# A change to a kernel

A Trainium2 kernel in raw Bass. Each change is traced through the code before it is run; then its result is given, and at the end why.

## The inputs

From the reference program:

~~~python
D_MODEL = 1024
BATCH = 1
SEQ = 512
DEPTH = 2
DEC_BATCH = 8
DEC_SEQ = 16
PAST_LEN = 128
CHUNK = 64
Q_BLOCK = 128
N_EVEN = (DEPTH + 1) // 2
N_ODD = DEPTH // 2
D_FF = ((8 * D_MODEL // 3 + 127) // 128) * 128
EPS = 1e-6
NEG_INF = -1e30
LRU_W = D_MODEL // 2
LRU_BLOCKS = 8
LRU_BLOCK = LRU_W // LRU_BLOCKS
LRU_C = 8.0
CONV_W = 4
FOX_HEADS = 8
FOX_DH = (D_MODEL // 2) // FOX_HEADS
FOX_W = FOX_HEADS * FOX_DH
EVEN_MIX_W = LRU_W + FOX_W
EVEN_PROJ = 2 * LRU_W + 3 * FOX_W + FOX_HEADS
DIFF_HEADS = 8
DIFF_DH = D_MODEL // (2 * DIFF_HEADS)
DIFF_W = DIFF_HEADS * 2 * DIFF_DH
ROT_DIM = DIFF_DH // 4
ROPE_THETA = 500000.0
kernel_name = 'streaming_hybrid_rglru_fox_diffattn_step'
_drawn_inputs = setup_inputs
def setup_inputs(seed: int = 0) -> dict:
    key = jax.random.key(seed)
    ks = jax.random.split(key, 24)
    nrm = jax.random.normal
    f32 = jnp.float32
    u = jax.random.uniform(ks[18], (N_EVEN, LRU_W), f32, 0.9, 0.999)
    s = u ** (1.0 / LRU_C)
    return {
        'x_prompt': nrm(ks[0], (BATCH, SEQ, D_MODEL), f32),
        'x_sample': nrm(ks[1], (DEC_BATCH, DEC_SEQ, D_MODEL), f32),
        'cache_fox_k': nrm(ks[2], (N_EVEN, DEC_BATCH, PAST_LEN, FOX_HEADS, FOX_DH), f32),
        'cache_fox_v': nrm(ks[3], (N_EVEN, DEC_BATCH, PAST_LEN, FOX_HEADS, FOX_DH), f32),
        'cache_fox_logf': jax.nn.log_sigmoid(2.0 + 0.5 * nrm(ks[4], (N_EVEN, DEC_BATCH, PAST_LEN, FOX_HEADS), f32)),
        'state_lru_h': 0.5 * nrm(ks[5], (N_EVEN, DEC_BATCH, LRU_W), f32),
        'state_lru_conv': nrm(ks[6], (N_EVEN, DEC_BATCH, CONV_W - 1, LRU_W), f32),
        'cache_diff_k': nrm(ks[7], (N_ODD, DEC_BATCH, PAST_LEN, DIFF_HEADS, 2 * DIFF_DH), f32),
        'cache_diff_v': nrm(ks[8], (N_ODD, DEC_BATCH, PAST_LEN, DIFF_HEADS, 2 * DIFF_DH), f32),
        'norm_g': 1.0 + 0.05 * nrm(ks[9], (DEPTH, 6, D_MODEL), f32),
        'w_ffn_in': nrm(ks[10], (DEPTH, 2, D_MODEL, 2 * D_FF), f32) * D_MODEL ** -0.5,
        'w_ffn_out': nrm(ks[11], (DEPTH, 2, D_FF, D_MODEL), f32) * D_FF ** -0.5,
        'w_in_even': nrm(ks[12], (N_EVEN, D_MODEL, EVEN_PROJ), f32) * D_MODEL ** -0.5,
        'b_fox_f': 2.0 + 0.5 * nrm(ks[13], (N_EVEN, FOX_HEADS), f32),
        'lru_conv_w': nrm(ks[14], (N_EVEN, CONV_W, LRU_W), f32) * CONV_W ** -0.5,
        'lru_conv_b': 0.01 * nrm(ks[15], (N_EVEN, LRU_W), f32),
        'lru_w_gates': nrm(ks[16], (N_EVEN, LRU_BLOCKS, LRU_BLOCK, 2 * LRU_BLOCK), f32) * LRU_BLOCK ** -0.5,
        'lru_b_gates': 0.01 * nrm(ks[17], (N_EVEN, LRU_BLOCKS, 2 * LRU_BLOCK), f32),
        'lru_lambda': jnp.log(s) - jnp.log1p(-s),
        'w_out_even': nrm(ks[19], (N_EVEN, EVEN_MIX_W, D_MODEL), f32) * EVEN_MIX_W ** -0.5,
        'w_in_odd': nrm(ks[20], (N_ODD, D_MODEL, 3 * DIFF_W), f32) * D_MODEL ** -0.5,
        'diff_lambda': 0.1 * nrm(ks[21], (N_ODD, 4, DIFF_DH), f32),
        'diff_subln_g': 1.0 + 0.05 * nrm(ks[22], (N_ODD, 2 * DIFF_DH), f32),
        'w_out_odd': nrm(ks[23], (N_ODD, DIFF_W, D_MODEL), f32) * DIFF_W ** -0.5,
    }
def setup_inputs(seed=0):
    import zlib
    import numpy as np
    out = dict(_drawn_inputs(seed))
    spreads = {}
    factors = {'lru_b_gates': 8.0}
    for name, (base, spread) in spreads.items():
        noise = np.random.default_rng([zlib.crc32(name.encode()), seed]).standard_normal(out[name].shape)
        drawn = base * np.exp(spread * noise) if base else spread * noise
        out[name] = jnp.asarray(drawn.astype(out[name].dtype))
    for name, factor in factors.items():
        out[name] = (out[name] * factor).astype(out[name].dtype)
    return out
~~~

## The kernel

This version passes the check below. Parts that the changes do not touch are left out, as marked.

~~~python
from contextlib import ExitStack
import concourse.bass as bass
from concourse import mybir
F32 = mybir.dt.float32
F32R = mybir.dt.float32r
ACT = mybir.ActivationFunctionType
ALU = mybir.AluOpType
AX = mybir.AxisListType
P = 128
EPS = 1e-6
D = 1024
KD = D // P
SEQ = 512
NS, TS = 8, 16
PAST = 128
TOK = SEQ + NS * TS
NT = TOK // P
NP = SEQ // P
# ... lines 19 to 21 left out
LW = 512
CL = LW // P
NH = 8
# ... lines 25 to 28 left out
UW = UP + NS * US
# ... lines 30 to 34 left out
C_ID, C_UT, C_ONE, C_SL, C_NT, C_NC, C_UB = (i * P for i in (0, 1, 2, 5, 6, 7, 8))
# ... lines 36 to 55 left out
def build_trunk(nc, a, o):
    ctx = ExitStack()
    with ctx:
# ... lines 59 to 66 left out
        raw = sb("raw", [P, 4, D])
# ... lines 68 to 71 left out
        att = sb("att", [P, 3456])
# ... lines 73 to 75 left out
        small = sb("small", [P, 512])
        ps = ctx.enter_context(nc.psum_tensor("ps", [P, 8, 512], F32))
        psf = ps[:, :, :].rearrange("p b n -> p (b n)")
        def view(t, at, *dims):
            n = 1
            for d in dims:
                n *= d
            flat = t[:, at:at + n]
            if len(dims) == 1:
                return flat
            names = "abcd"[:len(dims)]
            return flat.rearrange("p (%s) -> p %s" % (" ".join(names), " ".join(names)),
                                  **{k: d for k, d in zip(names[1:], dims[1:])})
# ... lines 89 to 95 left out
        rmax, rneg, rsum, rinv = (view(small, 100 + 8 * i, 2, 4) for i in range(4))
# ... lines 97 to 103 left out
        ident = con[:, C_ID:C_ID + P]
# ... lines 105 to 123 left out
        t_mm, t_out = sem("t_mm"), sem("t_out")
        tr_mm, tr_out = sem("tr_mm"), sem("tr_out")
        rope_done, pairs_done = sem("rope_done"), sem("pairs_done")
# ... lines 127 to 133 left out
        cq_mm, cq_done = sem("cq_mm"), sem("cq_done")
# ... lines 135 to 139 left out
        lru_end = sem("lru_end")
# ... lines 141 to 143 left out
        kc_in = [sem("kc_in0"), sem("kc_in1")]
        vc_in = [sem("vc_in0"), sem("vc_in1")]
        lf_in = sem("lf_in")
        kt_mm, kt_done = sem("kt_mm"), sem("kt_done")
        qb_done, ssc_mm, smax_done, sp_done = sem("qb_done"), sem("ssc_mm"), sem("smax_done"), sem("sp_done")
        sa_done, sat_mm, sat_done = sem("sa_done"), sem("sat_mm"), sem("sat_done")
        so_mm, so_done, sot_mm, sot_done = sem("so_mm"), sem("so_done"), sem("sot_mm"), sem("sot_done")
        pn_mm, pn_done, sn_mm, sn_done = sem("pn_mm"), sem("pn_done"), sem("sn_mm"), sem("sn_done")
        lam_exp, lam_sum = sem("lam_exp"), sem("lam_sum")
        nc_mm, nc_done = sem("nc_mm"), sem("nc_done")
        qk_mm, s_read, s_ready, p_done, c_done = sem("qk_mm"), sem("s_read"), sem("s_ready"), sem("p_done"), sem("c_done")
        pt_mm, pt_done, pv_mm, o_done = sem("pt_mm"), sem("pt_done"), sem("pv_mm"), sem("o_done")
# ... lines 156 to 166 left out
        lfp = view(arena, at, NS, NH)
        prod = view(arena, at + 64, P)
        wf = sb("wf", [P, KD, 2 * NH], F32R)
        nlb = view(arena, at + 192, P)
        lfp_b = view(arena, at + 320, P)
        lgn = view(arena, at + 448, NT, NH)
        hl_rows = view(arena, at + 488, LW)
        prow = view(att, 0, LW)
        wf_raw = view(att, LW, KD, NH)
        lam_in = view(att, 576, 4, DH)
        lam_pr = view(att, 832, 2, DH)
        conv_u, gelu_g = kTE, qTE
        r_c, i_c, t_c = (view(att, TOK * i, TOK) for i in range(3))
        f_rows = att[0:2 * NH, 3 * TOK:4 * TOK]
        hl = view(scratch, LW, CL, P)
        vO = view(arena, 0, NT, D)
        qTO = view(arena, NT * D, KD, TOK)
        kTO = view(arena, 2 * NT * D, KD, TOK)
# ... lines 185 to 191 stand in the diff
        kts = [view(att, 1152 * i, KD, PAST + TS) for i in range(2)]
        qbd = view(att, 2304, D + P)
        s_sp = [view(att, 2944, 1, PAST + TS), gain[:, 1, 0:288].rearrange("p (m n) -> p m n", m=2)]
        s_sa = [att[:, 3088:3344], gain[:, 1, 288:544]]
        s_sat = [view(att, 2016, P), gain[:, 1, 544:672]]
        pn_flat = view(att, 0, NH * P)
        ones3 = con[:, C_ONE:C_ONE + 3 * P]
        pn_b = view(att, 0, NH, NS, TS)
        cosb = view(con, C_COS, NT, 8)
        sinb = view(con, C_SIN, NT, 8)
        def bank(b, n=512, at=0):
            return ps[:, b, at:at + n]
        def out_bank(n, t):
            return (5 * n + t) % 8
        def sp_unit(sp, u, it, src):
            if it is not None or u >= 4:
                sp.wait_ge(lo_done, (u - 3) + 4 * it if it is not None else u - 3)
            dst = raw[:, u % 4, 0:src.shape[-1]] if len(src.shape) == 2 else \
                raw[:, u % 4, :].rearrange("p (k n) -> p k n", n=P)
            sp.dma_start(dst, src).then_inc(raw_in[u % 4], 16)
        def sp_pairs(sp, name, w, stride, pairs):
            u0 = UNITS[name]
            wv = w.rearrange("(k p) n -> p k n", p=P)
            def some(c, it):
                for cc in range(2):
                    for which in range(2):
                        u = u0 + 2 * cc + which + 2 * c
                        if it is None:
                            src = wv[:, :, which * stride + (c + cc) * P:which * stride + (c + cc + 1) * P]
                        else:
                            src = wv[:, :, bass.ds(which * stride + cc * P + it * (2 * P), P)]
                        sp_unit(sp, u, it, src)
# ... lines 224 to 226 left out
        def sp_rows(sp, u0, w, blocks, rows):
            for b, c0 in enumerate(blocks):
                wb = w[:, c0:c0 + BW].rearrange("(k p) n -> p k n", p=P)
                full = rows // 4
                with sp.Fori(0, full, 1) as it:
                    for j in range(4):
                        u = u0 + b * rows + j
                        src = wb[:, bass.ds(it * 4 + j, 1), :].rearrange("p a n -> p (a n)")
                        sp_unit(sp, u, it, src)
# ... lines 236 to 241 left out
        def sp_caches(sp, odd):
            w = (1 + odd) * 512
            kc, vc = (a["cache_diff_k"], a["cache_diff_v"]) if odd else (a["cache_fox_k"], a["cache_fox_v"])
            for s in range(NS):
                if s == 0:
                    sp.wait_ge(lo_done, UNITS["OO"] if odd else UNITS["EO"])
                if s >= 2:
                    sp.wait_ge(kt_mm, NS * odd + s - 1)
                if odd:
                    for m in range(2):
                        sp.dma_start(raw[:, s % 2, m * BW:(m + 1) * BW].rearrange("p (h d) -> p h d", d=DH),
                                     kc[0, s][:, :, m * DH:(m + 1) * DH]).then_inc(kc_in[s % 2], 16)
                else:
                    sp.dma_start(raw[:, s % 2, 0:w], kc[0, s].rearrange("t h d -> t (h d)")).then_inc(kc_in[s % 2], 16)
                if s >= 2:
                    sp.wait_ge(so_mm, NS * odd + s - 1)
                sp.dma_start(raw[:, 2 + s % 2, 0:w], vc[0, s].rearrange("t h d -> t (h d)")).then_inc(vc_in[s % 2], 16)
            sp.wait_ge(so_mm, NS * (odd + 1))
        @block.sync
        def _(sp):
            for t in range(NT):
                src = a["x_prompt"][0, t * P:(t + 1) * P, :] if t < NP else \
                    a["x_sample"].rearrange("s t d -> (s t) d")
                sp.dma_start(x[:, t, :], src).then_inc(x_in, 16)
# ... lines 266 to 276 left out
            for t in range(NT):
                sp.wait_ge(x_done, 5 * 5 + t + 1)
                dst = o["y_prompt"][0, t * P:(t + 1) * P, :] if t < NP else \
                    o["y_sample"].rearrange("s t d -> (s t) d")
                sp.dma_start(dst, x[:, t, :]).then_inc(out_sem, 16)
            sp.wait_ge(out_sem, 16 * NT)
        def act_hi(act, u, it, n):
# ... lines 284 to 286 left out
            return nc.scalar.activation(w_hi[:, u % 2, 0:n], raw[:, u % 4, 0:n], ACT.Copy)
        def dve_lo(dve, u, it, n):
            dve.wait_ge(hi_done, u + 1 if it is None else (u + 1) + 4 * it)
            return nc.vector.tensor_tensor(w_lo[:, u % 2, 0:n], raw[:, u % 4, 0:n],
# ... lines 291 to 294 left out
        def act_hi_b(act, u, it, k):
            act_hi(act, u, it, BW)
            nc.scalar.activation(w_hi[:, u % 2, BW:SLOT], at_chunk(k, it), ACT.Copy).then_inc(hi_done, 1)
# ... lines 298 to 347 left out
        def dve_ffn(dve, f):
            u0, c0, b0 = UNITS["A%d" % f], CHUNKS["A%d" % f], UNITS["B%d" % f]
            def hidden_half(c, it, half):
# ... lines 351 to 353 left out
                dst = hid[:, c, at0:at0 + w] if it is None else \
                    hid[:, bass.ds(it * 2 + c, 1), at0:at0 + w].rearrange("p a n -> p (a n)")
                nc.vector.tensor_tensor(dst, silu[:, half, 0:w], bank(4 * (c % 2) + 2 + half, w),
# ... lines 357 to 390 left out
        def pe_pairs(pe, name, p, chunks):
            u0, c0 = UNITS[name], CHUNKS[name]
            def product(c, it, which, half):
# ... lines 394 to 399 left out
                dst = bank(4 * (c % 2) + 2 * which + half, w)
                for k in range(KD):
# ... lines 402 to 404 left out
                    nc.tensor.matmul(dst, wl, xh, start=(k == 0), stop=False)
                    nc.tensor.matmul(dst, wh, xl, start=False, stop=False)
                    mm = nc.tensor.matmul(dst, wh, xh, start=False, stop=(k == KD - 1))
# ... lines 408 to 424 left out
        def pe_row_unit(pe, u, it, k, lhs, banks, start, stop, before=None, done=None):
            pe.wait_ge(lo_done, reg(u + 1, it, 2))
            wh, wl = w_hi[:, u % 2, 0:BW], w_lo[:, u % 2, 0:BW]
            for t in range(NT):
# ... lines 429 to 431 left out
                dst = bank(banks[t])
                nc.tensor.matmul(dst, xl, wh, start=start, stop=False)
                nc.tensor.matmul(dst, xh, wl, start=False, stop=False)
                mm = nc.tensor.matmul(dst, xh, wh, start=False, stop=stop)
# ... lines 436 to 438 left out
        def pe_last_units(pe, u, k, lhs, banks):
            pe.wait_ge(lo_done, u + 2)
            for t in range(NT):
                dst = bank(banks[t])
                for j in range(2):
                    wh, wl = w_hi[:, (u + j) % 2, 0:BW], w_lo[:, (u + j) % 2, 0:BW]
                    xh, xl = lhs(u + j, k + j, t)
                    nc.tensor.matmul(dst, xl, wh, start=False, stop=False)
                    nc.tensor.matmul(dst, xh, wl, start=False, stop=False)
                    mm = nc.tensor.matmul(dst, xh, wh, start=False, stop=(j == 1))
# ... lines 449 to 477 left out
        def act_result(act, p, n, tiles=range(NT)):
            for t in tiles:
# ... lines 480 to 483 left out
                nc.scalar.activation(tok[:, t, n * BW:(n + 1) * BW], bank(out_bank(n, t)), ACT.Copy).then_inc(m_out, 1)
        last_square = []
        def act_norm(act, p, nxt=None):
# ... lines 487 to 490 left out
            def sq_m(t):
# ... lines 492 to 494 left out
                nc.scalar.activation(scratch[:, :], tok[:, t, :], ACT.Square,
                                     accum_out=ss_m[:, t:t + 1]).then_inc(ss_m_done, 1)
            def sq_x(t):
# ... lines 498 to 502 left out
                nc.scalar.activation(scratch[:, :], x[:, t, :], ACT.Square,
                                     accum_out=ss_x[:, t:t + 1]).then_inc(ss_x_done, 1)
# ... lines 505 to 515 left out
        def pool_norm(pool, p):
            def inv(t, src, dst, ready, count, done):
                pool.wait_ge(ready, count)
                nc.gpsimd.tensor_scalar(vtmp[:, t:t + 1], src[:, t:t + 1], 1.0 / D, EPS, ALU.mult, ALU.add).then_inc(gs, 1)
                pool_count[0] += 1
                pool.wait_ge(gs, pool_count[0])
                nc.gpsimd.tensor_tensor(dst[:, t:t + 1], vtmp[:, t:t + 1], nhalf, ALU.pow).then_inc(done, 1)
# ... lines 523 to 555 left out
        def pe_xt(pe, name, j, t, c0=0):
# ... lines 557 to 561 left out
            for c in range(c0, KD):
                mm = nc.tensor.transpose(psf[:, xt_bank(j) + c * P:xt_bank(j) + (c + 1) * P],
                                         tok[:, t, c * P:(c + 1) * P], ident)
            mm.then_inc(xt_ps, 1)
        def xt_src(j, c0):
            return psf[:, xt_bank(j) + c0 * P:xt_bank(j) + D].rearrange("p (c n) -> p c n", n=P)
        def act_xt(act, name, j, t, c0=0):
            i = XT[name] + j
            act.wait_ge(xt_ps, i + 1)
            nc.scalar.activation(xT_hi[:, c0:KD, t * P:(t + 1) * P], xt_src(j, c0), ACT.Copy).then_inc(xt_hi, 1)
# ... lines 572 to 599 left out
        def pe_blocks(pe, name, first, blocks, t0, start=None, between=None):
            def one(b, it):
                def free(t):
                    if start and it is None and b == 0:
                        start(t)
                    elif t0 or b or it is not None:
                        pe.wait_ge(t_out, reg(t0 + 5 * (b - 1) + t + 1, it, 5))
# ... lines 607 to 635 left out
        def act_block_out(act, name, b, dest, t0, scale):
            for t in range(NT):
# ... lines 638 to 641 left out
                nc.scalar.activation(dest(t), bank(t), ACT.Copy, scale=scale).then_inc(t_out, 1)
# ... lines 643 to 648 left out
        def pe_tr(pe, i, src):
            if i >= 2:
                pe.wait_ge(tr_out, i - 1)
            for c in range(4):
                mm = nc.tensor.transpose(bank(5 + i % 2, P, c * P), src[:, c * P:(c + 1) * P], ident)
# ... lines 654 to 660 left out
        def dve_pairs(dve, k):
            dve.wait_ge(rope_done, k + 1)
            nc.vector.tensor_copy(scratch[:, :].rearrange("p (m h d) -> p m h d", m=2, d=DH),
                                  tok[:, NP, :].rearrange("p (h m d) -> p m h d", m=2, d=DH)).then_inc(pairs_done, 1)
        def dve_tr(dve, i, dst):
            dve.wait_ge(tr_mm, i + 1)
            nc.vector.tensor_copy(dst, bank(5 + i % 2).rearrange("p (c n) -> p c n", n=P)).then_inc(tr_out, 1)
        def pe_mix_out(pe, name, p, y):
            for n in range(2):
                banks = [out_bank(n, t) for t in range(NT)]
                def free(t):
                    if n == 0 and t == 0:
                        pe.wait_ge(xt_lo, XT[y] + NT)
                        if y == "yE":
                            pe.wait_ge(lru_end, 1)
# ... lines 676 to 686 left out
            act_result(act, p, 0)
            for i in range(KD + 2, 2 * KD):
                act_hi(act, u0 + i, None, BW).then_inc(hi_done, 1)
        def kv(odd):
            return (kTO, vO, KD) if odd else (kTE, vE, CL)
        def s_banks(s):
            return 2 + 3 * (s % 2)
        def pe_sample(pe, odd):
# ... lines 695 to 746 stand in the diff
                mm = nc.tensor.matmul(psf[:, 2 * 512 + c * wn:2 * 512 + (c + 1) * wn], v[:, NP, c * P:(c + 1) * P],
                                      pn_flat[:, c * wn:(c + 1) * wn], start=True, stop=True)
            mm.then_inc(sn_mm, 1)
            pe.wait_ge(sn_done, odd + 1)
            for c in range(n):
                mm = nc.tensor.transpose(psf[:, 5 * 512 + c * P:5 * 512 + (c + 1) * P], view(scratch, c * P, P), ident)
            mm.then_inc(sot_mm, 1)
# ... lines 754 to 782 stand in the diff
            sp_, sa = s_sp[odd], s_sa[odd]
            m = 1 + odd
            ot = view(scratch, 0, n, P)
            if not odd:
                dve.wait_ge(lf_in, 16)
                link(dve, nc.vector.tensor_scalar(nlb.rearrange("p (h q) -> p h q", q=TS),
                                                  lgf[:, NP, :].unsqueeze(2).to_broadcast([P, NH, TS]),
                                                  -1.0, None, ALU.mult))
            if not odd:
                for i in range(2):
                    nc.vector.memset(kts[i][:, CL, :], 0.0)
                    nc.vector.memset(kts[i][:, CL + 1, PAST:], 0.0)
                    nc.vector.tensor_copy(kts[i][:, CL + 1, 0:PAST], con[:, C_SL:C_SL + PAST])
            link(dve, nc.vector.memset(qbd, 0.0) if odd else nc.vector.memset(qbd[:, 0:CL * P + P], 0.0))
            def fill(s):
                g, q0 = NS * odd + s, SEQ + TS * s
                if g:
                    dve.wait_ge(ssc_mm, g)
                if odd:
                    for c in range(4):
                        j, m = c % 2, c // 2
                        nc.vector.tensor_copy(
                            qbd[64 * j:64 * j + 64, BW * m:BW * m + CL * (P + 2 * TS)]
                            .rearrange("p (i x) -> p i x", i=CL)[:, :, TS * j:TS * (j + 1)],
                            qT[64 * j:64 * j + 64, CL * m:CL * (m + 1), q0:q0 + TS])
                else:
                    for j in range(2):
                        nc.vector.tensor_copy(
                            qbd[64 * j:64 * j + 64, TS * j:TS * j + CL * (P + 2 * TS)]
                            .rearrange("p (c x) -> p c x", x=P + 2 * TS)[:, :, 0:TS],
                            qT[64 * j:64 * j + 64, :, q0:q0 + TS])
                    nc.vector.tensor_tensor(prod.rearrange("p (h q) -> p h q", q=TS),
# ... lines 815 to 817 left out
                    nc.vector.tensor_copy(lfp_b.rearrange("p (h q) -> p h q", q=TS),
                                          lfp[:, s, :].unsqueeze(2).to_broadcast([P, NH, TS]))
                    nc.vector.tensor_copy(kts[s % 2][:, CL, PAST:], con[:, C_UB + TS * s:C_UB + TS * (s + 1)])
                nc.vector.tensor_copy(kts[s % 2][:, 0:n, PAST:PAST + TS], kT[:, :, q0:q0 + TS]).then_inc(qb_done, 1)
            def softmax(s):
                g, b, j = NS * odd + s, s_banks(s), s % 2
                dve.wait_ge(ssc_mm, g + 1)
                if not odd:
                    link(dve, nc.vector.tensor_tensor(bank(b, TS, PAST), bank(b, TS, PAST), con[:, C_NS:C_NS + TS], ALU.add))
                link(dve, nc.vector.tensor_reduce(rmax[:, 0:m, j:j + 1], ps[:, b:b + m, 0:PAST + TS], AX.X, ALU.max))
                nc.vector.tensor_scalar(rneg[:, 0:m, j:j + 1], rmax[:, 0:m, j:j + 1], -1.0, None, ALU.mult).then_inc(smax_done, 1)
            def normalize(s):
                g, j = NS * odd + s, s % 2
                dve.wait_ge(sp_done, g + 1)
                link(dve, nc.vector.reciprocal(rinv[:, 0:m, j:j + 1], rsum[:, 0:m, j:j + 1]))
                if g:
                    dve.wait_ge(sat_mm, g)
                mine = sa[:, P + TS * s:P + TS * (s + 1)]
                if odd:
                    link(dve, nc.vector.tensor_scalar(sp_[:, 1, :], sp_[:, 1, :], rinv[:, 1, j:j + 1], lamc[:, 1:2],
                                                      ALU.mult, ALU.mult))
                    nc.vector.scalar_tensor_tensor(sa[:, 0:P], sp_[:, 0, 0:P], rinv[:, 0, j:j + 1], sp_[:, 1, 0:P],
                                                   ALU.mult, ALU.add)
                    nc.vector.scalar_tensor_tensor(mine, sp_[:, 0, P:P + TS], rinv[:, 0, j:j + 1], sp_[:, 1, P:P + TS],
                                                   ALU.mult, ALU.add).then_inc(sa_done, 1)
                else:
                    nc.vector.tensor_scalar(sa[:, 0:P], sp_[:, 0, 0:P], rinv[:, 0, j:j + 1], None, ALU.mult)
                    nc.vector.tensor_scalar(mine, sp_[:, 0, P:P + TS], rinv[:, 0, j:j + 1], None,
                                            ALU.mult).then_inc(sa_done, 1)
            def out(s):
                dve.wait_ge(so_mm, NS * odd + s + 1)
                if odd:
                    nc.vector.tensor_copy(ot[:, :, TS * s:TS * (s + 1)],
                                          bank(4, P).rearrange("p (h q) -> p h q", q=TS)).then_inc(so_done, 1)
                else:
                    for j in range(2):
                        oc = nc.vector.tensor_copy(ot[64 * j:64 * j + 64, :, TS * s:TS * (s + 1)],
                                                   ps[64 * j:64 * j + 64, 4, 0:P]
                                                   .rearrange("p (c x) -> p c x", x=2 * TS)[:, :, TS * j:TS * (j + 1)])
                    oc.then_inc(so_done, 1)
            fill(0)
            for s in range(NS):
                softmax(s)
                if s + 1 < NS:
# ... lines 862 to 865 left out
            dve.wait_ge(pn_mm, odd + 1)
            mine = con[:, C_UB:C_UB + P].rearrange("p (s q) -> p s q", q=TS)[:, :, TS - 1]
            nc.vector.tensor_tensor(pn_b, bank(6, P).rearrange("p (h q) -> p h q", q=TS).unsqueeze(2).to_broadcast([P, NH, NS, TS]),
                                    mine.unsqueeze(1).unsqueeze(3).to_broadcast([P, NH, NS, TS]), ALU.mult).then_inc(pn_done, 1)
            out(NS - 1)
            dve.wait_ge(so_done, NS * (odd + 1))
            dve.wait_ge(sn_mm, odd + 1)
            if odd:
                nc.vector.tensor_tensor(ot, ot, psf[:, 2 * 512:2 * 512 + D].rearrange("p (h x) -> p h x", x=P),
                                        ALU.add).then_inc(sn_done, 1)
            else:
                for j in range(2):
                    rows = slice(64 * j, 64 * j + 64)
                    oc = nc.vector.tensor_tensor(ot[rows], ot[rows], psf[rows, 2 * 512:2 * 512 + D]
                                                 .rearrange("p (c e x) -> p c e x", c=CL, e=2)[:, :, j, :], ALU.add)
                oc.then_inc(sn_done, 1)
            dve.wait_ge(sot_mm, odd + 1)
            dve.wait_ge(k_out, 32 * (odd + 1))
            dve.wait_ge(v_out, 32 * (odd + 1))
            dst = tok[:, NP, :] if odd else tok[:, NP, LW:D]
            nc.vector.tensor_copy(dst, psf[:, 5 * 512:5 * 512 + n * P]).then_inc(sot_done, 1)
        def steps(odd):
            if odd:
# ... lines 889 to 900 stand in the diff
                    w = (i + 1) * P
                    if n == 0:
                        pe.wait_ge(sot_done, odd + 1)
                        if not odd:
                            pe.wait_ge(hl_copied, 1)
                    if not odd:
                        if i == 0:
                            if h:
# ... lines 909 to 917 left out
                        c, pb = h // 2, 64 * (h % 2)
                        mm = nc.tensor.matmul(bank(sc_bank(n, odd), w), qTE[pb:pb + 64, c, i * P:(i + 1) * P],
                                              kTE[pb:pb + 64, c, 0:w], start=True, stop=True)
                    else:
                        if n >= 2:
                            pe.wait_ge(p_done, g - 1)
                        for m in range(2):
# ... lines 925 to 943 stand in the diff
                        pe.wait_ge(o_done, g - 1)
                    b = (6 if odd else 4) + n % 2
                    pt = (ptO if odd else ptE)[:, n % 2]
                    w = P if odd else DH
                    v = vO if odd else vE
                    for kb in range(i + 1):
                        mm = nc.tensor.matmul(bank(b, w), pt[:, kb, :], v[:, kb, h * w:(h + 1) * w],
                                              start=(kb == 0), stop=(kb == i))
                    mm.then_inc(pv_mm, 1)
# ... lines 953 to 959 stand in the diff
                    w = (i + 1) * P
                    if not odd and i == 0:
                        act.wait_ge(nc_mm, h + 1)
                        if h >= 2:
                            act.wait_ge(s_read, NP * (h - 1))
                        elif h == 0:
                            act.wait_ge(sot_done, 1)
                        nc.scalar.activation(negc[:, h % 2, :], bank(6), ACT.Copy).then_inc(nc_done, 1)
                    act.wait_ge(s_ready, g + 1)
                    r = slice(n % 4, n % 4 + 1)
                    if odd:
                        if n >= 3:
                            act.wait_ge(pt_mm, g - 2)
                        elif n == 0:
                            act.wait_ge(sot_done, 2)
                        for m in range(2):
# ... lines 976 to 986 stand in the diff
                        act.wait_ge(pv_mm, g - 1)
                    w = (i + 1) * P
                    pt = (ptO if odd else ptE)[:, n % 2, 0:i + 1, :]
                    nc.scalar.activation(pt, bank((4 if odd else 2) + n % 2, w).rearrange("p (k n) -> p k n", n=P),
                                         ACT.Copy).then_inc(pt_done, 1)
        def dve_prompt(dve, odd):
            st = steps(odd)
            g0 = NSTEP * odd
            def scores(n, i, h):
                g, w = g0 + n, (i + 1) * P
                r = slice(n % 4, n % 4 + 1)
                dve.wait_ge(qk_mm, g + 1)
                if odd:
                    b = sc_bank(n, odd)
                    both = ps[:, b:b + 2, i * P:w]
                    link(dve, nc.vector.tensor_tensor(both, both, con[:, C_NC:C_NC + P].unsqueeze(1).to_broadcast([P, 2, P]), ALU.add))
                    link(dve, nc.vector.tensor_reduce(rmax[:, :, r], ps[:, b:b + 2, 0:w], AX.X, ALU.max))
                    nc.vector.tensor_scalar(rneg[:, :, r], rmax[:, :, r], -1.0, None, ALU.mult).then_inc(s_ready, 1)
# ... lines 1005 to 1013 stand in the diff
                link(dve, nc.vector.tensor_tensor(s_t[:, i * P:w], s_t[:, i * P:w], con[:, C_NT:C_NT + P], ALU.add))
                link(dve, nc.vector.tensor_reduce(rmax[:, 0, r], s_t[:, 0:w], AX.X, ALU.max))
                nc.vector.tensor_scalar(rneg[:, 0, r], rmax[:, 0, r], -1.0, None, ALU.mult).then_inc(s_ready, 1)
            def combine(n, i, h):
                g, w = g0 + n, (i + 1) * P
# ... lines 1019 to 1024 stand in the diff
                link(dve, nc.vector.reciprocal(rinv[:, :, r], rsum[:, :, r]))
                link(dve, nc.vector.tensor_scalar(p2, p2, rinv[:, 1, r], lamc[:, 1:2], ALU.mult, ALU.mult))
                nc.vector.scalar_tensor_tensor(p1, p1, rinv[:, 0, r], p2, ALU.mult, ALU.add).then_inc(c_done, 1)
            def out(n, i, h):
                g = g0 + n
                dve.wait_ge(pv_mm, g + 1)
                if odd:
                    nc.vector.tensor_copy(tok[:, i, h * P:(h + 1) * P], bank(6 + n % 2, P)).then_inc(o_done, 1)
                else:
                    dve.wait_ge(c_done, g + 1)
                    nc.vector.tensor_scalar(tok[:, i, LW + h * DH:LW + (h + 1) * DH], bank(4 + n % 2, DH),
# ... lines 1036 to 1050 stand in the diff
            else:
                dve.wait_ge(sot_done, 2)
            k = (t + 1) % NT
            if k == 0:
                dve.wait_ge(subg_in, 16)
            sq = scratch[:, :]
            link(dve, nc.vector.tensor_tensor(sq, tok[:, t, :], tok[:, t, :], ALU.mult))
            nc.vector.tensor_reduce(s_ss, sq.rearrange("p (h d) -> p h d", d=P), AX.X, ALU.add).then_inc(sq_done, 1)
            dve.wait_ge(srs_done, k + 1)
            heads = tok[:, t, :].rearrange("p (h d) -> p h d", d=P)
            link(dve, nc.vector.tensor_tensor(heads, heads, s_rs.unsqueeze(2).to_broadcast([P, NH, P]), ALU.mult))
            nc.vector.scalar_tensor_tensor(heads, heads, 1.0 - LAM_INIT, sub_g.unsqueeze(1).to_broadcast([P, NH, P]),
                                           ALU.mult, ALU.mult).then_inc(tok_ready, 1)
# ... lines 1064 to 1112 left out
        def act_forget(act):
            act.wait_ge(f_mm, 1)
            for half, (at0, w) in enumerate(HALVES):
                nc.scalar.activation(f_rows[:, at0:at0 + w], ps[0:2 * NH, 5 + half, 0:w], ACT.Copy).then_inc(f_out, 1)
# ... lines 1117 to 1189 left out
        def pe_between(pe, m):
# ... lines 1191 to 1197 left out
            if m == K_AT:
                pe.wait_ge(i_done, CL)
                pe_cumulate(pe)
                pe.wait_ge(t_out, 5)
                for t in range(NT):
                    pe_tr(pe, t, tok[:, t, LW:D])
            if m == Q_AT:
                pe.wait_ge(t_out, 10)
                for t in range(NT):
                    pe_tr(pe, NT + t, tok[:, t, 0:LW])
        def act_lru(act, c, step):
            if step == 0:
# ... lines 1210 to 1212 left out
                nc.scalar.activation(r_c, psf[:, 5 * 512:5 * 512 + TOK], ACT.Sigmoid,
                                     bias=par[:, c, R_BR:R_BR + 1]).then_inc(r_done, 1)
                nc.scalar.activation(i_c, psf[:, 8 * 512 - TOK:8 * 512], ACT.Sigmoid,
                                     bias=par[:, c, R_BI:R_BI + 1]).then_inc(i_done, 1)
            elif step == 1:
# ... lines 1218 to 1222 left out
                nc.scalar.activation(r_c, r_c, ACT.Exp, scale=cl_a[:, c:c + 1]).then_inc(a_done, 1)
# ... lines 1224 to 1226 left out
        def act_even_blocks(act):
# ... lines 1228 to 1230 left out
            for m in range(3, 3 * KD):
                act_hi(act, UNITS["ET"] + m, None, BW).then_inc(hi_done, 1)
                if m == 3:
                    act.wait_ge(e_abs, 1)
                    nc.scalar.activation(lst2, lst1, ACT.Exp, scale=-1.0).then_inc(e_exp, 1)
# ... lines 1236 to 1244 left out
            nc.scalar.activation(xT_hi[:, 0:CL, :], gate, ACT.Copy).then_inc(ya_hi, 1)
        def dve_even_blocks(dve):
            link(dve, nc.vector.memset(hl, 0.0))
            for m in range(3, 3 * KD):
# ... lines 1249 to 1255 left out
                if m == K_AT + 2:
                    dve.wait_ge(cq_mm, 1)
                    nc.vector.tensor_copy(cq, bank(7, NP * NH, 64).rearrange("p (t h) -> p t h", h=NH)).then_inc(cq_done, 1)
# ... lines 1259 to 1264 left out
            nc.vector.tensor_tensor(xT_lo[:, 0:CL, :], gate, xT_hi[:, 0:CL, :].bitcast(F32),
                                    ALU.subtract).then_inc(lru_end, 1)
        def dve_lru(dve, c, step):
# ... lines 1268 to 1274 left out
            elif step == 1:
# ... lines 1276 to 1282 left out
                link(dve, nc.vector.tensor_tensor(h0a.unsqueeze(2), first_a, par[:, c, R_H0:R_H0 + NS].unsqueeze(2), ALU.mult))
# ... lines 1284 to 1296 left out
        def pe_last_rows(pe):
            pe.wait_ge(hl_ready, CL)
            for c in range(CL):
                mm = nc.tensor.transpose(bank(7, P, c * P), hl[:, c, :], ident)
            mm.then_inc(hl_ps, 1)
        def rope(dve, k):
# ... lines 1303 to 1311 left out
            nc.vector.tensor_tensor(x2, rot[2], rot[3], ALU.add).then_inc(rope_done, 1)
# ... lines 1313 to 1316 left out
        def _(act):
# ... lines 1318 to 1320 left out
            nc.scalar.activation(lamc[:, 2:4], lamc[:, 0:2], ACT.Exp).then_inc(lam_exp, 1)
            nc.scalar.activation(wf[:, :, 0:NH], wf_raw, ACT.Copy).then_inc(wf_hi_done, 1)
# ... lines 1323 to 1329 left out
            nc.scalar.activation(hl_rows[0:64, :], ps[0:64, 7, :], ACT.Copy).then_inc(hl_copied, 1)
# ... lines 1331 to 1356 left out
        def _(dve):
# ... lines 1358 to 1385 left out
            dve.wait_ge(t_out, 15 + 10)
# ... lines 1387 to 1393 left out
            dve.wait_ge(t_out, 15 + 30)
# ... lines 1395 to 1408 left out
        def _(pe):
# ... lines 1410 to 1425 left out
            pe.wait_ge(o_done, NSTEP)
# ... lines 1427 to 1435 left out
            pe.wait_ge(rope_done, 1)
            pe_tr_odd(pe, 10)
            pe_blocks(pe, "OT", 3, 3, 30)
            pe.wait_ge(rope_done, 2)
# ... lines 1440 to 1442 left out
            for j in range(NT):
                if j == 1:
                    pe.wait_ge(o_done, 2 * NSTEP)
# ... lines 1446 to 1450 left out
        def _(pool):
            rows = [(R_BUF, 24, a["state_lru_conv"][0].rearrange("s j c -> (s j) c")),
                    (R_H0, NS, a["state_lru_h"][0]), (R_CW, CW, a["lru_conv_w"][0]),
                    (R_CB, 1, a["lru_conv_b"]), (R_LAM, 1, a["lru_lambda"])]
            for r, n, src in rows:
                pool.dma_start(prow[r:r + n, :], src).then_inc(par_in, 16)
# ... lines 1457 to 1487 left out
            pool.wait_ge(t_out, 5)
            store("fox_k", tok[:, :, LW:D], k_out)
            pool.wait_ge(t_out, 15)
# ... lines 1491 to 1495 left out
            for name, r, n, form in [("p_lru_h", 0, 1, None), ("s_lru_h", 1, NS, None),
                                     ("p_lru_conv", 9, 3, "s j c -> (s j) c"), ("s_lru_conv", 12, 24, "s j c -> (s j) c")]:
                dst = o[name][0]
                pool.dma_start(dst.rearrange(form) if form else dst, hl_rows[r:r + n, :]).then_inc(out_sem2, 16)
# ... lines 1500 to 1509 left out
            pool.wait_ge(rope_done, 1)
            store("diff_k", tok, k_out)
            pool.wait_ge(t_out, 15 + 20)
# ... lines 1513 to 1533 left out
_OUTS = [('y_prompt', (1, SEQ, D)), ('y_sample', (NS, TS, D))] + _group('p_', 1, SEQ) + _group('s_', NS, TS)
def _constants():
# ... lines 1536 to 1545 left out
    pos = np.concatenate([np.arange(SEQ), PAST + np.tile(np.arange(TS), NS)]).astype(np.float32).reshape(NT, P).T
# ... lines 1547 to 1567 left out
~~~

## The check

Each version is built for the chip and then run in the instruction-level simulator with its race detector on. The run must end, and the outputs must be finite and agree with the reference within bounds. A version can fail by a data race, a semaphore race, a deadlock, NaN or inf, wrong values, a read of memory that it has not written, or a refusal by the build. The simulator fills memory that was never written with NaN and refuses most reads of bytes that still belong to an earlier tile.

## Change 1, to the kernel above

~~~diff
--- before.py
+++ after.py
@@ -185,7 +185,7 @@
         rot = [view(att, 640 * i, NT, 2 * NH, 8) for i in range(4)]
         sub_g = gain[:, 0, 0:P]
         negc = view(scratch, 0, 2, 512)
-        stE = view(att, 0, 3, 512)
+        stE = view(att, 0, 4, 512)
         ptE = view(att, 2048, 2, 4, P)
         pO = view(att, 0, 3, 2, 512)
         ptO = gain[:, 1, :].rearrange("p (a b c) -> p a b c", a=2, b=4)
@@ -695,52 +695,64 @@
             kT, v, n = kv(odd)
             sa, sat = s_sa[odd], s_sat[odd]
             w = P // n
+            def keys(s):
+                g = NS * odd + s
+                pe.wait_ge(kc_in[s % 2], 16 * ((NS // 2 + 2 * (s // 2 + 1)) if odd else s // 2 + 1))
+                if g:
+                    pe.wait_ge(kt_done, g)
+                for c in range(n):
+                    mm = nc.tensor.transpose(psf[:, c * P:(c + 1) * P], raw[:, s % 2, c * P:(c + 1) * P], ident)
+                mm.then_inc(kt_mm, 1)
+            def scores(s):
+                g = NS * odd + s
+                pe.wait_ge(kt_done, g + 1)
+                pe.wait_ge(qb_done, g + 1)
+                if s >= 2:
+                    pe.wait_ge(sp_done, g - 1)
+                b = s_banks(s)
+                for m in range(1 + odd):
+                    dst = bank(b + m, PAST + TS)
+                    for i in range(CL):
+                        c = CL * m + i
+                        mm = nc.tensor.matmul(dst, qbd[:, c * P:(c + 1) * P], kts[s % 2][:, c, :],
+                                              start=(i == 0), stop=(bool(odd) and i == CL - 1))
+                    if not odd:
+                        nc.tensor.matmul(dst, nlb, kts[s % 2][:, CL, :], start=False, stop=False)
+                        nc.tensor.matmul(dst, lfp_b, kts[s % 2][:, CL + 1, :], start=False, stop=False)
+                        mm = nc.tensor.matmul(dst, prod, ones3[:, 0:PAST + TS], start=False, stop=True)
+                mm.then_inc(ssc_mm, 1)
+            def turn(s):
+                g = NS * odd + s
+                pe.wait_ge(sa_done, g + 1)
+                if g:
+                    pe.wait_ge(sat_done, g)
+                nc.tensor.transpose(bank(7, P), sa[:, 0:P], ident).then_inc(sat_mm, 1)
+                if s == NS - 1:
+                    nc.tensor.transpose(bank(6, P), sa[:, P:2 * P], ident).then_inc(pn_mm, 1)
+            def output(s):
+                g = NS * odd + s
+                pe.wait_ge(sat_done, g + 1)
+                pe.wait_ge(vc_in[s % 2], 16 * (NS // 2 * odd + s // 2 + 1))
+                if g:
+                    pe.wait_ge(so_done, g)
+                for c in range(n):
+                    mm = nc.tensor.matmul(bank(4, w, c * w), raw[:, 2 + s % 2, c * P:(c + 1) * P],
+                                          sat[:, c * w:(c + 1) * w], start=True, stop=True)
+                mm.then_inc(so_mm, 1)
+            pe.wait_ge(t_out, 15 + 30 * odd)
+            pe.wait_ge(tr_out, 10 + 20 * odd)
+            if not odd:
+                pe.wait_ge(cq_done, 1)
+            keys(0)
             for s in range(NS + 1):
-                g = NS * odd + s
                 if s < NS:
-                    pe.wait_ge(kc_in[s % 2], 16 * ((NS // 2 + 2 * (s // 2 + 1)) if odd else s // 2 + 1))
-                    if g:
-                        pe.wait_ge(kt_done, g)
-                    if s == 0:
-                        pe.wait_ge(t_out, 15 + 30 * odd)
-                        pe.wait_ge(tr_out, 10 + 20 * odd)
-                        if not odd:
-                            pe.wait_ge(cq_done, 1)
-                    for c in range(n):
-                        mm = nc.tensor.transpose(psf[:, c * P:(c + 1) * P], raw[:, s % 2, c * P:(c + 1) * P], ident)
-                    mm.then_inc(kt_mm, 1)
-                    pe.wait_ge(kt_done, g + 1)
-                    pe.wait_ge(qb_done, g + 1)
-                    if s >= 2:
-                        pe.wait_ge(sp_done, g - 1)
-                    b = s_banks(s)
-                    for m in range(1 + odd):
-                        dst = bank(b + m, PAST + TS)
-                        for i in range(CL):
-                            c = CL * m + i
-                            mm = nc.tensor.matmul(dst, qbd[:, c * P:(c + 1) * P], kts[s % 2][:, c, :],
-                                                  start=(i == 0), stop=(bool(odd) and i == CL - 1))
-                        if not odd:
-                            nc.tensor.matmul(dst, nlb, kts[s % 2][:, CL, :], start=False, stop=False)
-                            nc.tensor.matmul(dst, lfp_b, kts[s % 2][:, CL + 1, :], start=False, stop=False)
-                            mm = nc.tensor.matmul(dst, prod, ones3[:, 0:PAST + TS], start=False, stop=True)
-                    mm.then_inc(ssc_mm, 1)
+                    scores(s)
                 if s:
-                    g, r = g - 1, s - 1
-                    pe.wait_ge(sa_done, g + 1)
-                    if g:
-                        pe.wait_ge(sat_done, g)
-                    nc.tensor.transpose(bank(7, P), sa[:, 0:P], ident).then_inc(sat_mm, 1)
-                    if s == NS:
-                        nc.tensor.transpose(bank(6, P), sa[:, P:2 * P], ident).then_inc(pn_mm, 1)
-                    pe.wait_ge(sat_done, g + 1)
-                    pe.wait_ge(vc_in[r % 2], 16 * (NS // 2 * odd + r // 2 + 1))
-                    if g:
-                        pe.wait_ge(so_done, g)
-                    for c in range(n):
-                        mm = nc.tensor.matmul(bank(4, w, c * w), raw[:, 2 + r % 2, c * P:(c + 1) * P],
-                                              sat[:, c * w:(c + 1) * w], start=True, stop=True)
-                    mm.then_inc(so_mm, 1)
+                    turn(s - 1)
+                if s + 1 < NS:
+                    keys(s + 1)
+                if s:
+                    output(s - 1)
             pe.wait_ge(pn_done, odd + 1)
             wn = NH // n * P
             for c in range(n):
@@ -754,29 +766,38 @@
         def act_sample(act, odd):
             kT, v, n = kv(odd)
             sp_, sat = s_sp[odd], s_sat[odd]
+            def keys(s):
+                g = NS * odd + s
+                act.wait_ge(kt_mm, g + 1)
+                if s >= 2:
+                    act.wait_ge(ssc_mm, g - 1)
+                if s == 0:
+                    act.wait_ge(rope_done if odd else lru_end, 2 if odd else 1)
+                nc.scalar.activation(kts[s % 2][:, 0:n, 0:PAST], psf[:, 0:n * P].rearrange("p (c t) -> p c t", t=PAST),
+                                     ACT.Copy).then_inc(kt_done, 1)
+            def exps(s):
+                g = NS * odd + s
+                act.wait_ge(smax_done, g + 1)
+                if g:
+                    act.wait_ge(sa_done, g)
+                for m in range(1 + odd):
+                    e = nc.scalar.activation(sp_[:, m, :], bank(s_banks(s) + m, PAST + TS), ACT.Exp,
+                                             bias=rneg[:, m, s % 2:s % 2 + 1], accum_out=rsum[:, m, s % 2:s % 2 + 1])
+                e.then_inc(sp_done, 1)
+            def turn(s):
+                g = NS * odd + s
+                act.wait_ge(sat_mm, g + 1)
+                if g:
+                    act.wait_ge(so_mm, g)
+                nc.scalar.activation(sat, bank(7, P), ACT.Copy).then_inc(sat_done, 1)
+            keys(0)
             for s in range(NS + 1):
-                g = NS * odd + s
+                if s:
+                    turn(s - 1)
                 if s < NS:
-                    act.wait_ge(kt_mm, g + 1)
-                    if s >= 2:
-                        act.wait_ge(ssc_mm, g - 1)
-                    if s == 0:
-                        act.wait_ge(rope_done if odd else lru_end, 2 if odd else 1)
-                    nc.scalar.activation(kts[s % 2][:, 0:n, 0:PAST], psf[:, 0:n * P].rearrange("p (c t) -> p c t", t=PAST),
-                                         ACT.Copy).then_inc(kt_done, 1)
-                    act.wait_ge(smax_done, g + 1)
-                    if g:
-                        act.wait_ge(sa_done, g)
-                    for m in range(1 + odd):
-                        e = nc.scalar.activation(sp_[:, m, :], bank(s_banks(s) + m, PAST + TS), ACT.Exp,
-                                                 bias=rneg[:, m, s % 2:s % 2 + 1], accum_out=rsum[:, m, s % 2:s % 2 + 1])
-                    e.then_inc(sp_done, 1)
-                if s:
-                    g -= 1
-                    act.wait_ge(sat_mm, g + 1)
-                    if g:
-                        act.wait_ge(so_mm, g)
-                    nc.scalar.activation(sat, bank(7, P), ACT.Copy).then_inc(sat_done, 1)
+                    exps(s)
+                if s + 1 < NS:
+                    keys(s + 1)
         def dve_sample(dve, odd):
             kT, v, n = kv(odd)
             qT = qTO if odd else qTE
@@ -889,12 +910,14 @@
                 return [(i * NH + h, i, h) for i in range(NP) for h in range(NH)]
             return [(h * NP + i, i, h) for h in range(NH) for i in range(NP)]
         NSTEP = NP * NH
+        BEHIND = (3, 2)
         def sc_bank(n, odd):
             return 2 * (n % 2) if odd else (0, 1, 7)[n % 3]
         def pe_prompt(pe, odd):
             st = steps(odd)
             g0 = NSTEP * odd
-            for j in range(NSTEP + 3):
+            d = BEHIND[odd]
+            for j in range(NSTEP + d + 1):
                 if j < NSTEP:
                     n, i, h = st[j]
                     g = g0 + n
@@ -925,19 +948,19 @@
                             mm = nc.tensor.matmul(bank(sc_bank(n, odd) + m, w), qTO[64 * m:64 * m + 64, h, i * P:(i + 1) * P],
                                                   kTO[64 * m:64 * m + 64, h, 0:w], start=True, stop=True)
                     mm.then_inc(qk_mm, 1)
-                if 2 <= j < NSTEP + 2:
-                    n, i, h = st[j - 2]
+                if d <= j < NSTEP + d:
+                    n, i, h = st[j - d]
                     g = g0 + n
                     pe.wait_ge(c_done if odd else p_done, g + 1)
                     if n >= 2:
                         pe.wait_ge(pt_done, g - 1)
                     b = (4 if odd else 2) + n % 2
-                    src = pO[:, n % 3, 0, :] if odd else stE[:, n % 3, :]
+                    src = pO[:, n % 3, 0, :] if odd else stE[:, n % 4, :]
                     for kb in range(i + 1):
                         mm = nc.tensor.transpose(bank(b, P, kb * P), src[:, kb * P:(kb + 1) * P], ident)
                     mm.then_inc(pt_mm, 1)
-                if j >= 3:
-                    n, i, h = st[j - 3]
+                if j > d:
+                    n, i, h = st[j - d - 1]
                     g = g0 + n
                     pe.wait_ge(pt_done, g + 1)
                     if n >= 2:
@@ -953,7 +976,8 @@
         def act_prompt(act, odd):
             st = steps(odd)
             g0 = NSTEP * odd
-            for j in range(NSTEP + 2):
+            d = BEHIND[odd]
+            for j in range(NSTEP + d):
                 if j < NSTEP:
                     n, i, h = st[j]
                     g = g0 + n
@@ -976,11 +1000,11 @@
                             e = nc.scalar.activation(pO[:, n % 3, m, 0:w], bank(sc_bank(n, odd) + m, w), ACT.Exp,
                                                      bias=rneg[:, m, r], accum_out=rsum[:, m, r])
                     else:
-                        e = nc.scalar.activation(stE[:, n % 3, 0:w], stE[:, n % 3, 0:w], ACT.Exp,
+                        e = nc.scalar.activation(stE[:, n % 4, 0:w], stE[:, n % 4, 0:w], ACT.Exp,
                                                  bias=rneg[:, 0, r], accum_out=rsum[:, 0, r])
                     e.then_inc(p_done, 1)
-                if j >= 2:
-                    n, i, h = st[j - 2]
+                if j >= d:
+                    n, i, h = st[j - d]
                     g = g0 + n
                     act.wait_ge(pt_mm, g + 1)
                     if n >= 2:
@@ -1005,9 +1029,9 @@
                     return
                 if i == 0:
                     dve.wait_ge(nc_done, h + 1)
-                if n >= 3:
-                    dve.wait_ge(pt_mm, g - 2)
-                s_t = stE[:, n % 3, :]
+                if n >= 4:
+                    dve.wait_ge(pt_mm, g - 3)
+                s_t = stE[:, n % 4, :]
                 nc.vector.scalar_tensor_tensor(s_t[:, 0:w], bank(sc_bank(n, odd), w), cq[:, i, h:h + 1],
                                                negc[:, h % 2, 0:w], ALU.add, ALU.add).then_inc(s_read, 1)
                 dve.wait_ge(s_read, g + 1)
@@ -1019,6 +1043,8 @@
                 r = slice(n % 4, n % 4 + 1)
                 dve.wait_ge(p_done, g + 1)
                 if not odd:
+                    if n >= 4:
+                        dve.wait_ge(o_done, g - 3)
                     nc.vector.reciprocal(rinv[:, 0, r], rsum[:, 0, r]).then_inc(c_done, 1)
                     return
                 p1, p2 = pO[:, n % 3, 0, 0:w], pO[:, n % 3, 1, 0:w]
@@ -1036,15 +1062,16 @@
                                             rinv[:, 0, n % 4:n % 4 + 1], None, ALU.mult).then_inc(o_done, 1)
             if odd:
                 dve_subnorm(dve, NP)
-            for j in range(NSTEP + 3):
+            d = BEHIND[odd]
+            for j in range(NSTEP + d + 1):
                 if j < NSTEP:
                     scores(*st[j])
                 if 1 <= j <= NSTEP:
                     combine(*st[j - 1])
-                if j >= 3:
-                    out(*st[j - 3])
-                    if odd and (j - 2) % NH == 0:
-                        dve_subnorm(dve, (j - 2) // NH - 1)
+                if j > d:
+                    out(*st[j - d - 1])
+                    if odd and (j - d) % NH == 0:
+                        dve_subnorm(dve, (j - d) // NH - 1)
         def dve_subnorm(dve, t):
             if t < NP:
                 dve.wait_ge(o_done, NSTEP + (t + 1) * NH)
~~~

### Trace

1. The hunks in order.
- `stE` grows from 3 to 4 slots of 512 (att 0..2048).
- `pe_sample` is split into keys, scores, turn and output, and keys(s+1) moves ahead of output(s-1). It touches banks 0/1, 2/3, 4, 5/6, 7 and kt_mm, ssc_mm, sat_mm, pn_mm, so_mm.
- `act_sample` now runs turn(s-1), exps(s), keys(s+1). It touches kts, s_sp, s_sat, rsum.
- `BEHIND = (3, 2)` sets the even prompt's transposes 3 behind and PV 4 behind. Odd keeps 2 and 3.
- ACT and PE index `stE[n % 4]`. DVE waits `pt_mm, g - 3` from n >= 4.
- Even combine gains `dve.wait_ge(o_done, g - 3)`. DVE out follows d.

2. Space. `stE` ends at 2048 and `ptE` is `view(att, 2048, 2, 4, P)`, 2048..3072, so they abut. The new slot, 1536..2048, crosses kts[1] (1152..2304) and s_sat[0] (2016..2144). Its first writer is DVE scores(3), after DVE itself wrote sot_done's copy, which waited on sot_mm. That transpose follows output(7) on PE, and MATMULs complete in program order. ACT's last write there is turn(7), which output(7) waited for. Afterwards `rot` (att 0..2560) is written by DVE rope. The last out waited pv_mm, and the slot's last transposes precede that on PE. Nothing else printed in the even prompt uses the range.

3. Sample, PE waits moved. The old s == 0 waits (t_out, tr_out, cq_done) now stand before keys(0), so they still precede the first transpose. kc_in and kt_done stay in keys. kt_done, qb_done, sp_done stay in scores. sa_done and sat_done stay in turn. sat_done, vc_in, so_done stay in output. No wait was dropped.

4. Sample, run by hand, even phase.
- PE: keys(0), scores(0), keys(1), scores(1), turn(0), keys(2), output(0), and so on; at s=7 scores(7), turn(6), output(6); at s=8 turn(7), output(7).
- ACT: keys(0), exps(0), keys(1), turn(0), exps(1), keys(2), ..., exps(7), turn(7).
- scores(1) needs kt_done 2 (ACT keys(1), after exps(0), which needs smax_done 1, which needs ssc_mm 1). These are available. It also needs qb_done 2, from the fill called under `if s + 1 < NS:`, which needs ssc_mm 1.
- turn(0) needs sa_done 1, from normalize(0), which needs sp_done 1.
- keys(2) needs kt_done 2 and kc_in[0] 32. SP's load for s=2 waits kt_mm 1, reached.
- output(0) needs sat_done 1: ACT turn(0) needs only sat_mm 1.

5. Can moving keys(s+1) ahead of output(s-1) close a cycle through SP? SP must pass `so_mm, s-1` for the V load of cache s before the K load of cache s+1. That is output(s-2), which PE issued one trip earlier. For s=4: keys(5) needs SP past so_mm 3, which is output(2), in trip 3. output(3) in trip 4 needs V load 3, behind so_mm 2. No cycle.

6. DVE's loop tail, lines 862 to 865, is left out. The printed pieces are fill, normalize and out. With out(s-1) before normalize(s), out needs output(s-1), which needs turn(s-1) on PE and ACT and keys(s+1), which needs kt_done s+1 from ACT's previous trip. None of these needs normalize(s). With the other order, normalize(s) needs exps(s), after ACT turn(s-1), which needs sat_mm s and so_mm s-1, both reached. Either order runs.

7. Slot reuse in the sample.
- ACT keys(s+1) overwrites kts[(s+1)%2], last read by scores(s-1). Its wait, `ssc_mm, g - 1` with g of s+1, means ssc_mm >= s. That is scores(s-1).
- PE keys(s+1) overwrites bank 0 (0 and 1 in odd); `kt_done, g` covers ACT's read of cache s.
- Score banks 2/5 (2,3/5,6): `sp_done, g - 1` covers exps(s-2), and DVE's read precedes that through smax_done.
- sat: `so_mm, g`. sp_ and rsum: `sa_done, g`. Bank 7: `sat_done, g`. Bank 4: `so_done, g`.
- pn transpose into bank 6 at s=7: in odd this bank held scores(7), but sa_done 16 follows exps(7). pn_b over kts[0] is written after pn_mm, later than every scores.
The odd phase starts at g=8 with full counts from the even one and the same waits; K counts 16*(4+2*(s//2+1)) are unchanged.

8. Prompt, even, bounds. PE and DVE run j=0..35 and index st[j-4] up to 31. ACT runs j=0..34 and copies st[j-3] up to 31. For odd, d=2 gives j>2, st[j-3], `(j-2)%NH`: identical to before.

9. Does stE have the right guard? scores(4) writes slot 0, last read by transposes(0). The wait is pt_mm >= 1. At n=31, pt_mm >= 28 covers transposes(27), slot 3. The in-place exp of n-4 precedes those transposes through p_done.

10. Could the deeper lag deadlock? Trip n=10. DVE scores(10) needs pt_mm 7: transposes(6), PE trip 9, needing p_done 7 and pt_done 5 (ACT copy(4), trip 7). It needs qk_mm 11 after PE trip 9's PV(5), which needs pt_done 6 (ACT trip 8, whose transposes(5) ran in PE trip 8) and o_done 4 (DVE out(3), trip 7). ACT copy(5) needs pv_mm 4 (PE trip 7). All earlier. At a head boundary, n=8, nc_done 3 comes from ACT trip 8, after copy(4), whose transposes are in PE trip 7. s_read 4 was reached. The score-bank waits in lines 909 to 917 are left out; sc_bank and its reader are unaltered, and s_read advances on the same trip as before.
Tail: out(31) at j=35 needs PV(31), PE j=35, which needs copy(31), ACT j=34, which needs transposes(31), PE j=34.

11. The 4-slot statistics under lag 4. rinv slot 0: reciprocal(4) runs at j=5. out(0) ran at j=4. The new wait is o_done >= 1, already issued, so it orders the pair and cannot hang. rneg slot: scores(4) overwrites what exp(0) read; combine(0) at j=1 waited p_done 1.
rsum slot: exp(4) on ACT overwrites what reciprocal(0) read at j=1. Formerly out(0) at j=3 waited c_done 1 before scores(4). Now it comes after scores(4). Is the pair still ordered? ACT waits s_ready 5, attached to a DVE instruction issued after reciprocal(0). The Trainium skill gives VectorE a strict FIFO with a pipeline flush after each op, but warns that the flush is no visibility fence for a dependent same-engine read. Here the concern is an earlier read having ended. DVE also waited for its own later instruction, `dve.wait_ge(s_read, g + 1)`, and on linked results, before s_ready. So several later completions stand between. The same form carries `qb_done`, one increment covering several earlier copies.

12. PSUM in the even prompt: scores 0,1,7; pt 2,3; PV 4,5; negc 6. pt: `pt_done, g - 1`. PV: `o_done, g - 1`. ptE slot: `pv_mm, g - 1`. All are two-deep and independent of d. Operands and engines are unchanged.

13. Weighing. No missing wait, wrong index or cycle was found. The riskiest new access is ACT's exp writing rsum[n%4] over reciprocal(n-4)'s read. It is closed by `s_ready, g + 1` behind the s_read wait. Next is the fourth stE slot, closed by `pt_mm, g - 3`. The unseen DVE loop tail leaves a little doubt. The forecast is that the version passes.

Verdict before the run: it passes the check (chance of passing: 90 in 100).

### Result

The version passed the check.

## Why change 1 passed

A near version failed with a data race:

~~~text
RaceCondition: Single-core race (core 0)
WRITE(small) without proper synchronization with prior op READ(small) which is DVE instruction #721, but this WRITE is only synchronized with DVE instructions through #719.
Prior Instruction I-5341 : DVE TensorScalarPtr wait:S[c_done]>=28 out=[dt.float32@tok_set+3968:[[5120, 128], [1, 64]]] in=[dt.float32@ps_set+2560:[[4096, 128], [1, 64]], dt.float32@small_set+127:[[512, 128], [1, 1]]] op0=AluOpType.mult reverse0=False op1=AluOpType.bypass reverse1=False apply_transpose=False is_tensor_scalar_addr=False is_scalar_tensor_tensor=False is_tensor_tensor_scan=False negate_second_output=False  update:S[o_done]++1
[cut]
~~~

From that version to this one:

~~~diff
--- before.py
+++ after.py
@@ -1044,4 +1044,6 @@
                 dve.wait_ge(p_done, g + 1)
                 if not odd:
+                    if n >= 4:
+                        dve.wait_ge(o_done, g - 3)
                     nc.vector.reciprocal(rinv[:, 0, r], rsum[:, 0, r]).then_inc(c_done, 1)
                     return
~~~

The weakest place is `rinv`, four slots indexed `n % 4`, once `BEHIND = (3, 2)` delays even outputs. `out(n)` now runs on trip n+4 and `reciprocal(n+4)` overwrites its slot on trip n+5.

Up to n=26, `scores(n+5)` stands between them, and its `dve.wait_ge(s_read, g + 1)` orders the earlier read. For n=27, `out(27)` runs on trip 31 after `scores(31)`. Trip 32 has no scores, so `combine(31)` follows with only its `p_done` wait. That wait reaches back, likely through `s_ready`, to the last instruction of `scores(31)`, likely #719.

The near version's message matches. #721 waits `c_done` >= 28, so n=27, and reads `small_set+127`, which is 124 + 3, slot 3. The message does not name the write; it is likely `reciprocal(31)`. The added `dve.wait_ge(o_done, g - 3)` waits for 28, the count `out(27)` raises.

The rule comes from the message: the checker wants proper synchronization even between two DVE instructions on the same slot. In the earlier kernel `out(27)` ran on trip 30, and the `s_read` wait in `scores(31)` covered it. The near version on a chip: not run.

The trace in hindsight. Step 11 decided it: it paired `reciprocal(4)` on trip 5 with `out(0)` on trip 4 and closed the pair with `o_done` >= 1. It did not show that only the last pair, n=27 and 31, depends on that line. Step 13 ranked the `rsum` overwrite as riskiest; the near run failed on `rinv`.

Step 6 rested on the left-out end of the DVE sample loop, and step 10 on the left-out score-bank waits; both said so. For the simulator, the pass settles both doubts and the `rsum` ordering of step 11.

To carry over. When a software pipeline's lag grows, pair each reused slot's last reader with its next writer in the drain trips too, where a stage that carried the same-engine wait no longer runs. The checker asks for a wait or an explicit drain between conflicting accesses even within one DVE queue.
